# A change to a kernel

A Trainium2 kernel in Tile. Each change is traced through the code before it is run; then its result is given, and at the end why.

## The inputs

From the reference program:

~~~python
D_MODEL = 1024
BATCH = 1
SEQ = 128
DEPTH = 2
DEC_BATCH = 1
DEC_SEQ = 512
PAST_LEN = 128
GRID_W = 64
ROPE_BASE = 10000.0
EPS = 1e-6
Q_BLOCK = 128
CHUNK = 128
D_FF = 4 * D_MODEL
N_MOD = 6
H_A = 4
NOPE_A = 64
ROPE_A = 32
V_A = 64
Q_RANK = 256
KV_RANK = 128
H_B = 4
DH_B = 32
H_C = 8
P_C = 64
N_C = 64
G_C = 2
CONV_K = 5
D_INNER = H_C * P_C
CONV_DIM = D_INNER + 2 * G_C * N_C
SPLIT_SIZES = (Q_RANK, KV_RANK, ROPE_A, H_B * 2 * DH_B, H_B * 2 * DH_B, H_B * 2 * DH_B, D_INNER, CONV_DIM, 2 * H_C)
D_IN_PROJ = sum(SPLIT_SIZES)
MIX_WIDTH = H_A * V_A + H_B * 2 * DH_B + D_INNER
kernel_name = 'hybrid_mla_diff_ssd_flow_step'
~~~

The reference program's inputs, by name, type and shape:

~~~text
x_prompt: float32 [1, 128, 1024]
x_sample: float32 [1, 512, 1024]
cache_mla_ckv: float32 [1, 2, 128, 128]
cache_mla_krope: float32 [1, 2, 128, 32]
cache_diff_k: float32 [1, 2, 128, 4, 64]
cache_diff_v: float32 [1, 2, 128, 4, 64]
state_ssm: float32 [1, 2, 2, 8, 64, 64]
c: float32 [1, 1024]
c_ctx: float32 [1024]
norm1_g: float32 [2, 1024]
norm2_g: float32 [2, 1024]
w_ada: float32 [2, 1024, 6144]
b_ada: float32 [2, 6144]
w_in: float32 [2, 1024, 2480]
w_out: float32 [2, 1024, 1024]
mla_q_norm_g: float32 [2, 256]
mla_kv_norm_g: float32 [2, 128]
w_uq: float32 [2, 256, 384]
w_ukv: float32 [2, 128, 512]
mla_qk_norm_q: float32 [2, 96]
mla_qk_norm_k: float32 [2, 96]
diff_q_norm_g: float32 [2, 32]
diff_k_norm_g: float32 [2, 32]
diff_lq1: float32 [2, 32]
diff_lk1: float32 [2, 32]
diff_lq2: float32 [2, 32]
diff_lk2: float32 [2, 32]
diff_subln_g: float32 [2, 64]
ssm_conv_w: float32 [2, 5, 768]
ssm_conv_b: float32 [2, 768]
ssm_A_log: float32 [2, 2, 8]
ssm_dt_bias: float32 [2, 2, 8]
ssm_D: float32 [2, 8]
ssm_norm_g: float32 [2, 512]
w_ff1: float32 [2, 1024, 4096]
w_ff2: float32 [2, 4096, 1024]
~~~

## The kernel

This version passes the check below. Parts that the changes do not touch are left out, as marked.

~~~python
import contextlib
import math
from contextlib import ExitStack
import numpy as np
import concourse.bass as bass
import concourse.bacc as bacc
import concourse.tile as tile
from concourse import mybir
from concourse.bass_utils import run_bass_kernel_spmd
F32 = mybir.dt.float32
F32R = mybir.dt.float32r
AF = mybir.ActivationFunctionType
ALU = mybir.AluOpType
AX = mybir.AxisListType
PSUM = bass.MemoryType.PSUM
MARK = None
P = 128
D = 1024
KD = D // P
NCTX = 128
NLAT = 512
T = NCTX + NLAT
NT = T // P
HT = T // 2
DEPTH = 2
EPS = 1e-6
D_FF = 4096
GRID_W = 64
H_A, NOPE, ROPE, V_A = 4, 64, 32, 64
QK_A = NOPE + ROPE
H_B, DH = 4, 32
# ... lines 32 to 46 left out
def _units():
# ... lines 48 to 67 left out
    for q in range(4):
        for m in range(8):
            items.append((f"f1_{q}_{m}", 1024))
        for m in range(8):
            items.append((f"f2_{q}_{m}", 1024))
    return items
NW = _table(UNIT, _units())
# ... lines 75 to 81 stand in the diff
    cp = ctx.enter_context(tc.tile_pool(name="cp", bufs=1))
    sp = ctx.enter_context(tc.tile_pool(name="sp", bufs=1))
    wp = ctx.enter_context(tc.tile_pool(name="wp", bufs=3))
    psp = ctx.enter_context(tc.tile_pool(name="psp", bufs=1, space=PSUM))
    dp = ctx.enter_context(tc.tile_pool(name="dp", bufs=1, space=bass.MemoryType.DRAM))
    def mark(s):
        if MARK:
            MARK(nc, s)
    @contextlib.contextmanager
    def after(ins):
        with ExitStack() as st_:
# ... lines 93 to 98 stand in the diff
        return f"{s}_{uid[0]}"
    def size(shape):
        n = 1
        for s in shape[1:]:
            n *= s
        return n
    def G(shape, dt=F32, name="g"):
        assert size(shape) <= GW, shape
        return sp.tile(list(shape), dt, tag="G", name=nm(name), bufs=NG)
    def X(shape, dt=F32, name="t"):
        assert size(shape) <= 648, shape
        return sp.tile(list(shape), dt, tag="X", name=nm(name), bufs=NX)
    def Y(shape, dt=F32, name="t"):
        assert size(shape) <= 512, shape
        return sp.tile(list(shape), dt, tag="Y", name=nm(name), bufs=NXS)
    def S(shape, tag, bufs=2, dt=F32):
        return sp.tile(list(shape), dt, tag=tag, name=nm(tag), bufs=bufs)
    def PA(name="pa"):
        return psp.tile([P, 2, 512], F32, tag="pa", name=nm(name), bufs=2)
    def PB(name="pb"):
        return psp.tile([P, 512], F32, tag="pb", name=nm(name), bufs=3)
    def PF(name="pf"):
        return psp.tile([P, 512], F32, tag="pf", name=nm(name), bufs=1)
# ... lines 122 to 132 stand in the diff
    def weave(need, *more):
        parts = list(need) + list(more)
        while any(p.live for p in need):
            e = min((p for p in parts if p.live), key=lambda p: (p.k + 0.5) / p.n)
            e.step()
    class Lag:
        def __init__(self, n):
            self.n, self.q = n, []
        def add(self, fn):
            self.q.append(fn)
            while len(self.q) > self.n:
                self.q.pop(0)()
# ... lines 145 to 148 left out
    def skewed(gens):
        live, gens = [], list(gens)
# ... lines 151 to 158 left out
    identr = cp.tile([P, P], F32R, name="identr")
    ident, ones = f(identr), f(masksr[:, 4])
    never = cp.tile([P, 2, P], F32R, name="never")
    blk2 = cp.tile([P, 2], F32, name="blk2")
    kinds = cp.tile([P, 13], F32, name="kinds")
    vecs = cp.tile([P, DEPTH, NVEC], F32, name="vecs")
    sc = cp.tile([P, KD, 2], F32, name="sc")
    sct = cp.tile([P, KD, 2], F32, name="sct")
    nc.scalar.dma_start(sc, a["cT"])
    nc.scalar.dma_start(vecs, a["vecs"].rearrange("l p n -> p l n"))
    x = {}
    xsave = dp.tile([P, KD, T], F32, name="xsave")
    def load_x(src, k, q=nc.sync):
# ... lines 172 to 177 stand in the diff
    def V(l, name, i=0, n=1):
        o = VEC[name][0] + i
        return vecs[:, l, o:o + n]
    act.activation(out=sct, in_=sc, func=AF.Tanh, scale=0.5)
    vec.scalar_tensor_tensor(out=sct, in0=sct, scalar=1.0, in1=sc, op0=ALU.add, op1=ALU.mult)
# ... lines 183 to 187 left out
    def raw_weights(l, name):
        off, n = UNIT[name]
        raw = wp.tile([P, SLOT], F32, tag="wr", name=nm("wr"), bufs=NWR)
# ... lines 191 to 193 left out
        hi = wp.tile([P, SLOT], F32R, tag="wh", name=nm("wh"), bufs=NWH)
        lo = wp.tile([P, SLOT], F32R, tag="wl", name=nm("wl"), bufs=NWL)
# ... lines 196 to 201 left out
    class Weights:
        def __init__(self, l, names, ahead, raws={}):
            self.l, self.names, self.ahead, self.raws, self.made = l, names, ahead, raws, {}
            self.pos = 0
# ... lines 206 to 214 left out
        act.copy(out=hi, in_=src)
        vec.tensor_tensor(out=lo, in0=src, in1=f(hi), op=ALU.subtract)
# ... lines 217 to 225 left out
        ps = PA("fm")
# ... lines 227 to 234 left out
    def ada_finish(l, j, ps, ms=slice(0, KD)):
        n = ms.stop - ms.start
        b = V(l, "bada", j * 8 + ms.start, n)
        vec.tensor_tensor(out=mods[l][:, j, ms], in0=ps, in1=b.unsqueeze(2).to_broadcast([P, n, 2]), op=ALU.add)
# ... lines 239 to 247 left out
    act.copy(out=sch[:, :, 0:2], in_=sc)
    act.copy(out=scz[:, :, 0:2], in_=sc)
    vec.tensor_tensor(out=sch[:, :, 2:4], in0=sc, in1=f(sch[:, :, 0:2]), op=ALU.subtract)
    class AdaPE:
        def __init__(self, l, j, on_pool):
            self.l, self.j, self.n, self.raws, self.on_pool = l, j, 0, [], on_pool
# ... lines 254 to 259 left out
        def step(self, n=1):
            for _ in range(n):
# ... lines 262 to 264 left out
                if k == 0:
                    self.ps = PB("adap")
                raw = self.raws[self.n]
                hi, lo = Y([P, 512], F32R, name="wah"), Y([P, 512], F32R, name="wal")
                act.copy(out=hi, in_=raw)
                (pool if self.n in self.on_pool else vec).tensor_tensor(out=lo, in0=raw, in1=f(hi), op=ALU.subtract)
                pe.matmul(self.ps[:4], sch[:, k, :], hi, start=(k == 0), stop=False)
                pe.matmul(self.ps[:4], scz[:, k, :], lo, start=False, stop=(k == KD - 1))
                self.n += 1
                if k == KD - 1:
# ... lines 275 to 281 stand in the diff
            p4 = pt[:, :16].rearrange("p (m q v) -> p m q v", q=2, v=2)
            sm = S([P, 4, 2], "adah", 2)
            act.copy(out=sm, in_=p4[:, :, 1])
            vec.tensor_tensor(out=sm, in0=p4[:, :, 0], in1=sm, op=ALU.add)
            ada_finish(self.l, self.j, sm, slice(4 * h, 4 * h + 4))
# ... lines 287 to 293 stand in the diff
        pt = S([P, 8, 2], "adapt", 2)
        raws = [fetch(0), fetch(1)]
        def columns(qr, acc):
            pp = PB("adad")
            for m in range(2):
                for v in range(2):
                    c = 2 * m + v
                    pe.matmul(pp[:, c:c + 1], acc[:, v, m * P:(m + 1) * P], ones[:, 0:1], start=True, stop=True)
            act.copy(out=pt[:, qr * 2:qr * 2 + 2], in_=pp[:, :4].rearrange("p (m v) -> p m v", v=2))
        lag = []
        for i in range(16):
            qr, k2 = divmod(i, 4)
# ... lines 306 to 312 stand in the diff
                r = raws[i][:, kk]
                for v in range(2):
                    s_ = sc[:, k, v:v + 1]
                    if k == 0:
                        act.activation(out=acc[:, v], in_=r, func=AF.Copy, scale=s_)
                    elif v == 0 or k in ADA_DVE[l]:
                        vec.scalar_tensor_tensor(out=acc[:, v], in0=r, scalar=s_, in1=acc[:, v], op0=ALU.mult, op1=ALU.add)
                    else:
                        t_ = X([P, 256], name="adat")
                        act.activation(out=t_, in_=r, func=AF.Copy, scale=s_)
                        pool.tensor_tensor(out=acc[:, v], in0=acc[:, v], in1=t_, op=ALU.add)
# ... lines 324 to 337 left out
    def ada_rows(items):
        mark("fill")
        row = [[Y([P, 512], name="crow") for _ in range(2)] for _ in range(2)]
        for v in range(2):
            for h in range(2):
                pt = PB("crow")
                for i in range(4):
                    k = 4 * h + i
                    pe.matmul(pt[:, i * P:(i + 1) * P], sc[:, k, v:v + 1].to_broadcast([P, P]), ident, start=True, stop=True)
                act.copy(out=row[v][h], in_=pt)
# ... lines 348 to 354 stand in the diff
        for i, (l, j, m, h) in enumerate(units):
            if m == 0 and h == 0:
                res = S([P, 2, KD, 2], "adares", 2)
            for v in range(2):
                junk = X([P, 512], name="junk")
                sum_ = res[:, h, m, v:v + 1]
                if 2 * h + v in ROWS_POOL:
                    pool.tensor_tensor(out=junk, in0=raws[i], in1=row[v][h], op=ALU.mult)
                    act.activation(out=junk, in_=junk, func=AF.Copy, accum_out=sum_)
                else:
                    vec.scalar_tensor_tensor(out=junk, in0=raws[i], scalar=1.0, in1=row[v][h], op0=ALU.mult, op1=ALU.mult,
                                             accum_out=sum_)
# ... lines 367 to 375 left out
    class Norm:
        def __init__(self, early=True):
            self.zh, self.zl, self.early = [], [], early
        def square(self, k, eng=pool):
            sq = X([P, T], name="nsq")
# ... lines 381 to 401 left out
        def rows(self):
            pss = PB("nss")
            for t in range(NT):
                ts = slice(t * P, (t + 1) * P)
# ... lines 406 to 409 left out
        def spread(self):
            R = S([P, T], "nR", 1)
# ... lines 412 to 428 left out
    def residual(l, j, m, ps, hs=(0, 1)):
        for h, c0, c1, t0, v in PIECES:
# ... lines 431 to 435 left out
    def zhalves(ps, c=0):
        return [(ps[:, 0, c:HT + 2], slice(c, HT + 2)), (ps[:, 1, :HT], slice(HT + 2, T + 2))]
    def first_units(W, names, nrm, then=None, late=None):
        ps = [PA("fm") for _ in names]
# ... lines 440 to 455 left out
        rows = S([P, NROW], "rows", 1)
        nc.sync.dma_start(rows, a["rows"][l])
        return rows
    def mixing(l, nrm, fill, late=None, raws={}):
        scA, scB = QK_A ** -0.5, DH ** -0.5
        W = Weights(l, ["xbc0", "xbc1", "xbc2", "xbc3", "dv0", "dv1", "xbc4", "xbc5"] + ORDER, 0 if late else 1, raws)
        rows = load_rows(l) if l else rows0
        def R(name, i=0, n=None):
            o, m = ROW[name]
            return rows[:, o + i:o + i + (m if n is None else n)]
# ... lines 466 to 471 left out
        def padded(ps, z=None):
# ... lines 473 to 526 left out
        W.ahead = 1
# ... lines 528 to 535 left out
        ps = [PA("fm") for _ in range(2)]
# ... lines 537 to 560 left out
        nlam = S([P, 1], "nlam", 1)
# ... lines 562 to 568 left out
        gsub = S([P, 1], "gsub", 1)
        vec.tensor_scalar(out=gsub, in0=V(l, "gsub"), scalar1=1.0 - lam_init, scalar2=None, op0=ALU.mult)
        pool.tensor_scalar(out=R("qkq"), in0=R("qkq"), scalar1=scA, scalar2=None, op0=ALU.mult)
# ... lines 572 to 590 left out
        tak = tables("qkk", NOPE, "tak")
        def rope_add(out, xin, tabs, t, ng, tmp, eng=vec):
# ... lines 593 to 597 left out
            for pr2 in range(2):
                d0, s0 = 8 * pr2, 8 * (1 - pr2)
# ... lines 600 to 605 left out
        def tm_chunk(names, n, lab):
            for tp in TP:
                ps = PA("tm")
                for i, t in enumerate(tp):
                    mark(lab)
                    ws = [W(x_) for x_ in names]
                    ts = slice(t * P, (t + 1) * P)
# ... lines 613 to 625 left out
        vB = []
        krope = S([P, NT + 1, 32], "krope", 1)
        def gate(ci, names, n):
            lab = f"{l}z"
            for tp, ps in tm_chunk(names, n, lab):
                if tp:
# ... lines 632 to 636 left out
                    if ci == 1:
                        act.copy(out=krope[:, tp[0]:tp[0] + m], in_=ps[:, :m, 256:288])
                        if tp[0] == 0:
                            nc.sync.dma_start(a["o_kr"][l], krope[:, 0])
# ... lines 641 to 643 left out
                    for i, t in enumerate(tp):
                        yh = ys[t][:, ci * 256:(ci + 1) * 256]
                        vec.scalar_tensor_tensor(out=yh, in0=yh, scalar=0.5, in1=th[:, i], op0=ALU.mult, op1=ALU.mult)
                        gates[t] += 1
# ... lines 648 to 664 stand in the diff
                mark(f"{l}xbc")
                if i < 4:
                    j = order[i]
# ... lines 668 to 679 left out
        for _ in parts:
# ... lines 681 to 686 left out
        qB, kB = [], []
        nc.sync.dma_start(krope[:, NT], a["ckr"][l])
        cqf, ckf, rqs = [], [], []
        def dqk(names, tabs, out, key):
            lab = f"{l}dqk"
            for tp, ps in tm_chunk(names, 256, lab):
                if tp:
# ... lines 694 to 697 left out
                    sq = X([P, 2, 256], name="dsq")
                    act.activation(out=sq[:, :m], in_=xn[:, :m], func=AF.Square)
                    ss = S([P, 16], "ss16", 2)
# ... lines 701 to 705 left out
                    xr = G([P, 2, 256], name="dxr")
                    tmp = X([P, 2, 256], name="dtmp")
                    for i, t in enumerate(tp):
                        w = lambda t_: t_[:, i].rearrange("p (g d) -> p g d", d=32)
                        rope_add(w(xr), w(xn), tabs, t, 8, w(tmp))
                        if t == 0 and key:
                            nc.sync.dma_start(a["o_dk"][l], xr[:, 0])
                    if key and m == 1:
                        nc.sync.dma_start(xr[:, 1], a["cdk"][l])
                    out.append(xr)
                yield
        stacks = {}
# ... lines 718 to 748 stand in the diff
            for j in range(3):
                mark(f"{l}cq")
                ps = fm_unit(*W(f"c{j}"), hh, hl)
                cf = G([P, T], name="cqf")
                act.activation(out=v2(cf), in_=ps[:, :, :HT], func=AF.Copy, scale=V(l, "gq", j) if j < 2 else V(l, "gkv"))
                sq = X([P, T], name="csq")
                act.activation(out=v2(sq), in_=ps[:, :, :HT], func=AF.Square)
                (cqf if j < 2 else ckf).append(cf)
                sqs.append(sq)
# ... lines 758 to 760 left out
            for t in range(NT):
                ts = slice(t * P, (t + 1) * P)
# ... lines 763 to 768 left out
            rq = rsqrt(v10, 10)
# ... lines 770 to 774 left out
            pt = PB("ckvT")
# ... lines 776 to 780 left out
        def projections():
            for what in PORDER:
                if what == "z":
                    yield from gate(0, ["z00", "z01"], 256)
                    yield from gate(1, ["z10", "z11"], 288)
                elif what == "dq":
                    yield from dqk(["dq0", "dq1"], tq, qB, False)
                elif what == "dk":
                    yield from dqk(["dk0", "dk1"], tk, kB, True)
                else:
                    yield from lowrank()
        mCh, mCl = [], []
        def ssd():
            lab = f"{l}ssd"
            mark(lab)
            NB = NT * 16
            fl = lambda t_: t_.rearrange("p c h -> p (c h)")
            dt = S([P, NT, 16], "dt", 1)
            tmp = Y([P, 5, NB], name="dtmp")
            e_, s_, s2, ac_ = (tmp[:, i] for i in range(4))
# ... lines 801 to 1049 left out
            pt = PB("yT")
# ... lines 1051 to 1055 left out
            for j in range(4):
                mark(lab)
                pt = PB("yT")
# ... lines 1059 to 1062 left out
        qA, kA, vA = [], {}, []
        def qk_finish(xn, t, gname, tabs, out):
            g = R(gname, 0, NOPE)
            vec.tensor_tensor(out=out[:, :, :NOPE], in0=xn[:, :, :NOPE],
                              in1=g.unsqueeze(1).to_broadcast([P, 4, NOPE]), op=ALU.mult)
            tmp = X([P, 4, 32], name="ropetmp")
            rope_add(out[:, :, NOPE:], xn[:, :, NOPE:], tabs, t, 4, tmp)
        def prep_a():
            lab = f"{l}prepA"
            rq, rq2 = rqs
            wk = G([P, 512], name="wukv")
            nc.sync.dma_start(wk, a["W"][l, :, UNIT["wukv"][0]:UNIT["wukv"][0] + 512])
            wu = []
            for k in range(2):
                wu.append(G([P, 384], name="wuq"))
                o = UNIT["wuq"][0] + k * 384
# ... lines 1079 to 1113 stand in the diff
                for h in range(4):
                    pe.transpose(pt[:QK_A, h * P:(h + 1) * P], xr[:, h], ident)
                kA[t] = G([QK_A, 4, P], name="kA")
                act.copy(out=kA[t], in_=pt[:QK_A].rearrange("p (h t) -> p h t", h=4))
            def query_tile(t):
# ... lines 1119 to 1125 left out
                sq = Y([P, 4, QK_A], name="qsq")
# ... lines 1127 to 1129 left out
                ss = S([P, 4], "ss4", 2)
                vec.tensor_reduce(out=ss, in_=sq, axis=AX.X, op=ALU.add)
                vv = S([P, 4], "vv4", 2)
# ... lines 1133 to 1139 left out
                xr = Y([P, 4, QK_A], name="qxr")
                qk_finish(xq, t, "qkq", taq, xr)
                yield
                mark(lab)
                pt = PF("qaT")
                for h in range(4):
                    pe.transpose(pt[:QK_A, h * P:(h + 1) * P], xr[:, h], ident)
                q_ = G([QK_A, 4, P], name="qA")
                act.copy(out=q_, in_=pt[:QK_A].rearrange("p (h t) -> p h t", h=4))
                qA.append(q_)
            yield from skewed([key_tile(t) for t in (NT, 0, 1, 2, 3, 4)] + [query_tile(t) for t in range(NT)])
# ... lines 1151 to 1175 stand in the diff
                yield
        def pv_ctx(probs, vt, evac, lab):
            mark(lab)
            pt_ = PB("pTc")
            for h in range(4):
                pe.transpose(pt_[:, h * P:(h + 1) * P], probs[h], ident)
            pc_ = Y([P, 512], name="pT")
            act.copy(out=pc_, in_=pt_)
            yield
# ... lines 1185 to 1192 stand in the diff
            mixh[j], mixl[j] = G([P, T], F32R, name="mixh"), G([P, T], F32R, name="mixl")
            for t0, t1 in ((0, 4), (4, 5)):
                pt_ = PB("oT")
                for t in range(t0, t1):
                    pe.transpose(pt_[:, (t - t0) * P:(t - t0 + 1) * P], o[:, t], ident)
                ts = slice(t0 * P, t1 * P)
                src = pt_[:, :(t1 - t0) * P]
                if scale is None:
                    evac_split(mixh[j][:, ts], mixl[j][:, ts], src)
# ... lines 1202 to 1205 left out
        def attention(scores_ctx, scores, make_pv_ctx, make_pv, lab, close=None):
            live = []
            def pvstep(n):
                while n and live:
                    try:
                        next(live[0])
                        n -= 1
                    except StopIteration:
                        live.pop(0)
# ... lines 1215 to 1220 left out
            for h in range(4):
                probs = []
                for qi in range(4):
                    mark(lab)
                    n = len(fins)
                    pr, fin_ = scores(h, qi + 1)
                    fins.append(fin_)
                    probs.append(pr)
                    finish(n)
                    if qi == 0 and prev is not None:
# ... lines 1231 to 1237 stand in the diff
                            cpr = Y([P, 4, P], name="cprob")
                        fins.append(scores_ctx(h, cpr[:, h]))
                        cprobs.append(cpr[:, h])
                    yield
                prev = probs
            finish(len(fins))
            live.append(make_pv_ctx(cprobs))
            pvstep(2)
            if close:
                live.append(close(0))
            live.append(make_pv(3, prev))
            if close:
                live.append(close(1))
            while live:
                pvstep(1)
                yield
        mixh, mixl = {}, {}
        su0 = S([P, NT, H_B], "su0", 1)
# ... lines 1256 to 1303 stand in the diff
            sB = X([P, 2 * NT, 64], name="sB")
            ob = oB[pr_].rearrange("p t (h d) -> p (t h) d", d=64)
            act.activation(out=sB, in_=ob, func=AF.Square)
# ... lines 1307 to 1310 left out
            s0 = su0[:, :, 2 * pr_:2 * pr_ + 2]
            vec.tensor_reduce(out=vs, in_=sB, axis=AX.X, op=ALU.add)
            vec.scalar_tensor_tensor(out=e_, in0=s0, scalar=EPS, in1=s0, op0=ALU.mult, op1=ALU.mult)
# ... lines 1314 to 1321 left out
        def att_a():
            lab = f"{l}attA"
            mark(lab)
            oA = [G([P, NT, 2, 64], name="oA") for _ in range(2)]
            suA = S([P, NT, H_A], "suA", 1)
            def scores_ctx(h, out):
                ps = PB("scAc")
                pe.matmul(ps[:, :P], qA[0][:, h], kA[0][:, h], start=True, stop=True)
                softmax(ps[:, :P], out, False, suA[:, 0, h:h + 1])
                return lambda: None
            def scores(h, q):
# ... lines 1333 to 1339 stand in the diff
                r = S([P, 4], "rsA", 4)
                vec.reciprocal(out=r, in_=suA[:, 0])
                for j in range(2):
                    hs = slice(2 * j, 2 * j + 2)
                    vec.tensor_tensor(out=oA[j][:, 0], in0=po[:, hs], in1=r[:, hs].unsqueeze(2).to_broadcast([P, 2, 64]),
                                      op=ALU.mult)
            def ev(h):
                def go(po):
                    r = S([P, 4], "rsA", 4)
                    vec.reciprocal(out=r, in_=suA[:, 1:, h])
                    vec.tensor_tensor(out=oA[h // 2][:, 1:, h % 2], in0=po, in1=r.unsqueeze(2).to_broadcast([P, 4, 64]),
                                      op=ALU.mult)
                return go
            def close(j):
                mark(lab)
                turned(oA[j].rearrange("p t h d -> p t (h d)"), j)
                yield
            yield from attention(scores_ctx, scores, lambda pr: pv_ctx(pr, vA, ev_ctx, lab),
                                 lambda h, pr: pv(pr, vA, h, ev(h), lab), lab, close)
        def wo1():
            lab = f"{l}wo"
            xsrc = a["xT"] if l == 0 else xsave
            load_x(xsrc, 0)
            for m in range(KD):
                if m + 1 < KD:
                    load_x(xsrc, m + 1)
                for hf in range(2):
                    mark(lab)
                    hi, lo = W(f"wo1_{m}")
                    ps = PF("wo1")
                    ts = slice(hf * HT, (hf + 1) * HT)
                    fm([(ps[:, :HT], ts)], hi, lo, [None] * 2 + [mixh[2], mixh[3]] + mCh, [None] * 2 + [mixl[2], mixl[3]] + mCl,
                       range(2, 8), 2, 7)
                    residual(l, 2, m, ps, (hf,))
                    yield
# ... lines 1375 to 1391 stand in the diff
        while fill.live:
            fill.step()
        nrm2 = Norm()
        for h in range(2):
            for mi in range(4):
# ... lines 1397 to 1399 left out
                ps = PA("wo2")
# ... lines 1401 to 1406 left out
    def sub_all(sub_norm):
        gens = [sub_norm(0), sub_norm(1)]
        for i in range(3):
            for g in gens:
# ... lines 1411 to 1417 stand in the diff
    ADA_DVE = ((1, 4, 7), (1, 4, 7))
    CONV_POOL = ()
# ... lines 1420 to 1426 stand in the diff
    def feed_forward(l, nrm, fill):
        names = []
        for q in range(4):
            names += [f"f1_{q}_{m}" for m in range(8)] + [f"f2_{q}_{m}" for m in range(8)]
        W = Weights(l, names, 1)
        nxt = Norm()
        mark(f"{l}ff")
        ready = first_units(W, names[:2], nrm)
        for q in range(4):
            uh, ul = [], []
            for m in range(8):
                mark(f"{l}ff")
                ps = ready.pop(0) if ready else fm_unit(*W(f"f1_{q}_{m}"), nrm.zh, nrm.zl, zhalves)
                t_, b = nrm.out(ps)
# ... lines 1441 to 1490 left out
    act.copy(out=identr, in_=id_)
# ... lines 1492 to 1506 left out
        act.copy(out=masksr[:, 0:4, :], in_=mk)
# ... lines 1508 to 1579 left out
    gsub = np.concatenate([i["diff_subln_g"]] * 2, axis=1)[:, :, None]
    arr["vecs"] = c_(np.concatenate([fm(i["norm1_g"]), fm(i["norm2_g"]), fm(i["b_ada"]), fm(i["mla_q_norm_g"]),
                                     fm(i["mla_kv_norm_g"]), cw, fm(i["ssm_conv_b"]), gsub, fm(i["ssm_norm_g"])], axis=2))
    row = np.concatenate([i["mla_qk_norm_q"], i["mla_qk_norm_k"], i["diff_q_norm_g"], i["diff_k_norm_g"],
                          i["diff_lq1"], i["diff_lk1"], i["diff_lq2"], i["diff_lk2"],
                          i["ssm_A_log"].reshape(DEPTH, 16), i["ssm_dt_bias"].reshape(DEPTH, 16), i["ssm_D"]], axis=1)
# ... lines 1586 to 1607 left out
    for name, shape in OUTS.items():
# ... lines 1609 to 1617 left out
~~~

## The check

Each version is built for the chip and then run in the instruction-level simulator with its race detector on. The run must end, and the outputs must be finite and agree with the reference within bounds. A version can fail by a data race, a semaphore race, a deadlock, NaN or inf, wrong values, a read of memory that it has not written, or a refusal by the build. The simulator fills memory that was never written with NaN and refuses most reads of bytes that still belong to an earlier tile. Tile gives a tile its slot at its first write; tiles of one tag take their slots in the order in which the code first writes them, while other ready work may be reordered; a deadlock over slots is found when the kernel is built.

## Change 1, to the kernel above

~~~diff
--- before.py
+++ after.py
@@ -75,7 +75,7 @@
 SLOT = 1152
 GW = T + 2
 ADA_T = [(0, 5)] + [(1, j) for j in (1, 0, 2, 3, 4, 5)]
-NG, NX, NXS = 44, 6, 7
+NG, NX, NXS = 43, 7, 9
 NWR, NWH, NWL = 2, 3, 2
 def build(nc, tc, a, ctx):
     vec, act, pool, pe = nc.vector, nc.scalar, nc.gpsimd, nc.tensor
@@ -93,6 +93,8 @@
             for i_ in ins:
                 st_.enter_context(tc.issue_after(i_.ins))
             yield
+    def ahead(n):
+        return tc.high_priority(offset=n) if n else contextlib.nullcontext()
     uid = [0]
     def nm(s):
         uid[0] += 1
@@ -122,11 +124,12 @@
     def f(ap):
         return ap.bitcast(F32)
     class Part:
-        def __init__(self, gen, n):
-            self.gen, self.n, self.k, self.live = gen, n, 0, True
+        def __init__(self, gen, n, front=0):
+            self.gen, self.n, self.k, self.live, self.front = gen, n, 0, True, front
         def step(self):
             try:
-                next(self.gen)
+                with ahead(self.front):
+                    next(self.gen)
                 self.k += 1
             except StopIteration:
                 self.live = False
@@ -172,6 +175,9 @@
         x[k] = G([P, T], name="x")
         q.dma_start(x[k], src[:, k])
     pool.memset(ones, 1.0)
+    shifts = [cp.tile([P, 4, 97], F32R, name=f"shifts{i}") for i in range(2)]
+    for s_ in shifts:
+        pool.memset(f(s_), 0.0)
     mhalf = cp.tile([P, 32], F32, name="mhalf")
     pool.memset(mhalf, -0.5)
     M_LF, M_LB, M_SF, M_SB = range(4)
@@ -275,7 +281,7 @@
                     self.half(h)
         def half(self, h):
             pt = PB("adat")
-            row = wp.tile([P, 2, 256], F32, tag="wc", name=nm("adarow"), bufs=2).rearrange("p k c -> p (k c)")[:4]
+            row = X([4, 512], name="adarow")
             act.copy(out=row, in_=self.ps[:4])
             for m in range(4):
                 pe.transpose(pt[:, 4 * m:4 * m + 4], row[:, m * P:(m + 1) * P], ident[:4, :4])
@@ -287,7 +293,7 @@
     def ada_dve(l, j):
         def fetch(i):
             qr, k2 = divmod(i, 4)
-            raw = wp.tile([P, 2, 256], F32, tag="wa", name=nm("wa"), bufs=3)
+            raw = Y([P, 2, 256], name="wa")
             nc.sync.dma_start(raw, a["w_ada"][k2 * 256:(k2 + 1) * 256, j * 1024 + qr * 256:j * 1024 + (qr + 1) * 256]
                               .rearrange("(k p) c -> p k c", p=P))
             return raw
@@ -306,7 +312,7 @@
             if k2 == 0:
                 if len(lag) == 2:
                     columns(*lag.pop(0))
-                acc = wp.tile([P, 2, 256], F32, tag="wc", name=nm("wc"), bufs=2)
+                acc = Y([P, 2, 256], name="wc")
                 lag.append((qr, acc))
             for kk in range(2):
                 k = 2 * k2 + kk
@@ -348,7 +354,7 @@
         units = [(l, j, m, h) for l, j in items for m in range(KD) for h in range(2)]
         def fetch(i):
             l, j, m, h = units[i]
-            raw = wp.tile([P, 512], F32, tag="wa", name=nm("wa"), bufs=3)
+            raw = Y([P, 512], name="wa")
             nc.sync.dma_start(raw, a["w_adaT"][ADA_T.index((l, j)), m, :, h * 512:(h + 1) * 512])
             return raw
         raws = [fetch(0), fetch(1)]
@@ -648,17 +654,20 @@
                 yield
         def values():
             lab = f"{l}dv"
-            vB.extend(G([P, 2, 256], name="vB") for _ in range(3))
+            vB.extend(G([P, 2, H_B, 65], name="vB") for _ in range(3))
+            for v_ in vB:
+                pool.memset(v_[:, :, :, 64:65], 1.0)
+            heads = lambda t_: t_.rearrange("p t (h d) -> p t h d", d=64)
             for tp, ps in tm_chunk(["dv0", "dv1"], 272, lab):
                 if tp:
                     m, t0 = len(tp), tp[0]
                     vec.tensor_tensor(out=dtr[:, t0:t0 + m], in0=ps[:, :m, 256:272],
                                       in1=R("dtb").unsqueeze(1).to_broadcast([P, m, 16]), op=ALU.add)
-                    act.copy(out=vB[t0 // 2][:, :m], in_=ps[:, :m, :256])
+                    act.copy(out=vB[t0 // 2][:, :m, :, :64], in_=heads(ps[:, :m, :256]))
                     if t0 == 0:
-                        nc.sync.dma_start(a["o_dv"][l], vB[0][:, 0])
+                        nc.sync.dma_start(a["o_dv"][l].rearrange("p (h d) -> p h d", d=64), vB[0][:, 0, :, :64])
                 yield tp
-            nc.sync.dma_start(vB[2][:, 1], a["cdv"][l])
+            nc.sync.dma_start(vB[2][:, 1, :, :64], a["cdv"][l].rearrange("p (h d) -> p h d", d=64))
         def convs():
             order = (2, 3, 0, 1) if late else (0, 1, 2, 3)
             for i in range(6):
@@ -718,31 +727,62 @@
         def stack():
             lab = f"{l}attB"
             lag = Lag(1)
+            def boxed(src, t, h, key, box, i):
+                sv = src[t // 2][:, t % 2, h * 64:(h + 1) * 64].rearrange("p (m d) -> p m d", m=2)
+                s1, s2 = (32, 64) if key else (64, 32)
+                b3 = box[:, i, :, :96].rearrange("p m (r d) -> p m r d", r=3)
+                pool.tensor_copy(out=b3[:, :, 0:s1 // 32 + 1:s1 // 32], in_=sv.unsqueeze(2).to_broadcast([P, 2, 2, 32]))
+                BOX.tensor_tensor(out=box[:, i, :, s2:s2 + 32], in0=sv, in1=f(box[:, i, :, 0:32]), op=ALU.subtract)
             for h in range(H_B):
                 for i in range(3):
-                    for key, src in ((1, kB), (0, qB)):
+                    mark(lab)
+                    box = X([P, 2, 2, 97], F32R, name="box")
+                    pool.memset(f(box[:, :, :, 96:97]), 1.0)
+                    for t in range(2):
+                        boxed(kB, 2 * i + t, h, True, box, t)
+                    def keys(h=h, i=i, box=box):
                         mark(lab)
-                        n = 1 if i == 2 and not key else 2
-                        box = X([P, 2, 2, 96], F32R, name="box")
-                        sv = src[i].rearrange("p t (g d) -> p t g d", d=32)
-                        s1, s2 = (32, 64) if key else (64, 32)
-                        for t in range(n):
-                            sv = src[i][:, t, h * 64:(h + 1) * 64].rearrange("p (m d) -> p m d", m=2)
-                            pool.tensor_copy(out=box[:, t].rearrange("p m (r d) -> p m r d", r=3)[:, :, 0:s1 // 32 + 1:s1 // 32],
-                                     in_=sv.unsqueeze(2).to_broadcast([P, 2, 2, 32]))
-                            vec.tensor_tensor(out=box[:, t, :, s2:s2 + 32], in0=sv, in1=f(box[:, t, :, 0:32]), op=ALU.subtract)
-                        def later(h=h, i=i, key=key, n=n, box=box):
-                            mark(lab)
-                            pt = PB("stkT")
-                            for m in range(2):
-                                for t in range(n):
-                                    c = (2 * m + t) * P
-                                    pe.matmul(pt[:96, c:c + P], box[:, t, m], identr, start=True, stop=True)
-                            st_ = G([96, 2, 2, P], F32R, name="stk")
-                            act.copy(out=st_[:, :, :n], in_=pt[:96].rearrange("p (m t c) -> p m t c", m=2, t=2)[:, :, :n])
-                            stacks[h, key, i] = st_
-                        lag.add(later)
+                        pt = PB("stkT")
+                        for m in range(2):
+                            for t in range(2):
+                                c = (2 * m + t) * P
+                                pe.matmul(pt[:97, c:c + P], box[:, t, m], identr, start=True, stop=True)
+                        st_ = G([97, 2, 2, P], F32R, name="stk")
+                        act.copy(out=st_, in_=pt[:97].rearrange("p (m t c) -> p m t c", m=2, t=2))
+                        stacks[h, 1, i] = st_
+                    lag.add(keys)
+                    yield
+                boxes = {}
+                for ts in ((0, 1), (2, 3), (4,)):
+                    mark(lab)
+                    box = X([P, 2, 2, 96], F32R, name="box")
+                    for i, t in enumerate(ts):
+                        boxed(qB, t, h, False, box, i)
+                        boxes[t] = box[:, i]
+                    if ts[0] < 4:
                         yield
+                def queries(m, h=h, boxes=boxes):
+                    mark(lab)
+                    pt = PB("stkT")
+                    for t in range(1, NT):
+                        pe.matmul(pt[:96, (t - 1) * P:t * P], boxes[t][:, m], identr, start=True, stop=True)
+                    st_ = G([97, 512], F32R, name="stq")
+                    act.copy(out=st_[:96], in_=pt[:96])
+                    stacks[h, 0, m] = st_
+                def queries_ctx(h=h, boxes=boxes):
+                    mark(lab)
+                    pt = PB("stkT")
+                    for m in range(2):
+                        pe.matmul(pt[:96, m * P:(m + 1) * P], boxes[0][:, m], identr, start=True, stop=True)
+                    st_ = Y([96, 2, P], F32R, name="stqc")
+                    act.copy(out=st_, in_=pt[:96, :256].rearrange("p (m c) -> p m c", m=2))
+                    stacks[h, 0, 2] = st_
+                lag.add(lambda q_=queries: q_(0))
+                yield
+                lag.add(lambda q_=queries: q_(1))
+                yield
+                lag.add(queries_ctx)
+                yield
             yield from lag.flush()
         def lowrank():
             sqs = []
@@ -1079,35 +1119,55 @@
                 nc.sync.dma_start(wu[k], a["W"][l, :, o:o + 384])
             ckc = X([P, P], name="ckc")
             nc.sync.dma_start(ckc, a["cckvT"][l])
-            vA.extend(G([P, 2, 256], name="vA") for _ in range(3))
+            vA.extend(G([P, 2, H_A, 64], name="vA") for _ in range(3))
+            mark(lab)
+            krr = S([P, NT + 1, 32], "krr", 1)
+            krs = S([P, NT + 1], "krs", 1)
+            tmp = X([P, NT + 1, 32], name="krtmp")
+            lat = slice(1, NT)
+            pool.tensor_tensor(out=tmp, in0=krope, in1=krope, op=ALU.mult)
+            vec.tensor_reduce(out=krs, in_=tmp, axis=AX.X, op=ALU.add)
+            vec.tensor_scalar(out=krs, in0=krs, scalar1=1.0 / QK_A, scalar2=EPS, op0=ALU.mult, op1=ALU.add)
+            for t in (0, NT):
+                pool.tensor_tensor(out=krr[:, t], in0=krope[:, t], in1=tak[0][:, 0], op=ALU.mult)
+            tmp = X([P, NT - 1, 32], name="krtmp")
+            halfs = lambda t_: t_.rearrange("p t (h e) -> p t h e", h=2)
+            pool.tensor_tensor(out=krr[:, lat], in0=krope[:, lat], in1=tak[0][:, lat], op=ALU.mult)
+            for p2_ in range(2):
+                d_, s_ = slice(8 * p2_, 8 * p2_ + 8), slice(8 - 8 * p2_, 16 - 8 * p2_)
+                pool.tensor_tensor(out=halfs(tmp)[:, :, :, d_], in0=halfs(krope[:, lat])[:, :, :, s_],
+                                   in1=halfs(tak[1][:, lat])[:, :, :, d_], op=ALU.mult)
+            pool.tensor_tensor(out=krr[:, lat], in0=krr[:, lat], in1=tmp, op=ALU.add)
+            pool.tensor_tensor(out=R("qkq", 0, NOPE), in0=R("qkq", 0, NOPE), in1=R("qkk", 0, NOPE), op=ALU.mult)
+            yield
             def key_tile(t):
                 mark(lab)
                 ps = PF("kva")
                 pe.matmul(ps, ckf[0][:, t * P:(t + 1) * P] if t < NT else ckc, wk[:, :512], start=True, stop=True)
                 p4 = ps.rearrange("p (h d) -> p h d", h=4)
-                kc = Y([P, 4, QK_A], name="kcat")
-                vf = vA[t // 2][:, t % 2].rearrange("p (h d) -> p h d", h=4)
-                pool.tensor_copy(kc[:, :, NOPE:], krope[:, t].unsqueeze(1).to_broadcast([P, 4, 32]))
+                kc = Y([P, 4, NOPE], name="kcat")
+                vf = vA[t // 2][:, t % 2]
                 if t < NT:
-                    act.activation(out=kc[:, :, :NOPE], in_=p4[:, :, :NOPE], func=AF.Copy, scale=rq[:, 5 + t:6 + t])
+                    act.activation(out=kc, in_=p4[:, :, :NOPE], func=AF.Copy, scale=rq[:, 5 + t:6 + t])
                     act.activation(out=vf, in_=p4[:, :, NOPE:], func=AF.Copy, scale=rq[:, 5 + t:6 + t])
                 else:
-                    act.copy(out=kc[:, :, :NOPE], in_=p4[:, :, :NOPE])
+                    act.copy(out=kc, in_=p4[:, :, :NOPE])
                     act.copy(out=vf, in_=p4[:, :, NOPE:])
-                sq = Y([P, 4, QK_A], name="ksq")
+                sq = Y([P, 4, NOPE], name="ksq")
                 act.activation(out=sq, in_=kc, func=AF.Square)
                 yield
                 mark(lab)
                 ss = S([P, 4], "ss4", 2)
                 vec.tensor_reduce(out=ss, in_=sq, axis=AX.X, op=ALU.add)
                 vv = S([P, 4], "vv4", 2)
-                vec.tensor_scalar(out=vv, in0=ss, scalar1=1.0 / QK_A, scalar2=EPS, op0=ALU.mult, op1=ALU.add)
+                vec.tensor_scalar(out=vv, in0=ss, scalar1=1.0 / QK_A, scalar2=krs[:, t:t + 1], op0=ALU.mult, op1=ALU.add)
                 r = rsqrt(vv, 4)
                 yield
                 mark(lab)
-                vec.tensor_tensor(out=kc, in0=kc, in1=r.unsqueeze(2).to_broadcast([P, 4, QK_A]), op=ALU.mult)
                 xr = Y([P, 4, QK_A], name="kxr")
-                qk_finish(kc, 0 if t == NT else t, "qkk", tak, xr)
+                vec.tensor_tensor(out=xr[:, :, :NOPE], in0=kc, in1=r.unsqueeze(2).to_broadcast([P, 4, NOPE]), op=ALU.mult)
+                pool.tensor_tensor(out=xr[:, :, NOPE:], in0=krr[:, t].unsqueeze(1).to_broadcast([P, 4, 32]),
+                                   in1=r.unsqueeze(2).to_broadcast([P, 4, 32]), op=ALU.mult)
                 yield
                 mark(lab)
                 pt = PF("kaT")
@@ -1151,25 +1211,28 @@
         KT = [2, 3, 4, 5, 1]
         def softmax(ps_view, ov, two, su):
             nb = S([P, 1], "nb", 4)
-            vec.tensor_reduce(out=nb, in_=ps_view, axis=AX.XY if two else AX.X, op=ALU.max, negate=True)
-            act.activation(out=ov, in_=ps_view, func=AF.Exp, bias=nb, accum_out=su)
+            with ahead(A_MAX):
+                vec.tensor_reduce(out=nb, in_=ps_view, axis=AX.XY if two else AX.X, op=ALU.max, negate=True)
+            with ahead(A_EXP):
+                act.activation(out=ov, in_=ps_view, func=AF.Exp, bias=nb, accum_out=su)
         def pv(probs, vt, h, evac, lab):
             pc_ = [None] * 5
             for i in range(6):
                 mark(lab)
                 if i < 5:
                     pt_ = PB("pT")
-                    for q in range(4):
-                        pe.transpose(pt_[:, q * P:(q + 1) * P], probs[q][:, i * P:(i + 1) * P], ident)
-                    pc_[i] = Y([P, 512], name="pT")
-                    act.copy(out=pc_[i], in_=pt_)
+                    with ahead(A_PT):
+                        for q in range(4):
+                            pe.transpose(pt_[:, q * P:(q + 1) * P], probs[q][:, i * P:(i + 1) * P], ident)
+                        pc_[i] = Y([P, 512], name="pT")
+                        act.copy(out=pc_[i], in_=pt_)
                 if i:
                     if i == 1:
                         po = PB("po")
                     kt = KT[i - 1]
                     for q in range(4):
                         pe.matmul(po[:, q * 64:(q + 1) * 64], pc_[i - 1][:, q * P:(q + 1) * P],
-                                  vt[kt // 2][:, kt % 2, h * 64:(h + 1) * 64],
+                                  vt[kt // 2][:, kt % 2, h],
                                   start=(i == 1 and q == 0), stop=(i == 5 and q == 3))
                 if i == 5:
                     evac(po[:, :256].rearrange("p (t d) -> p t d", d=64))
@@ -1185,8 +1248,7 @@
             mark(lab)
             po = PB("poc")
             for h in range(4):
-                pe.matmul(po[:, h * 64:(h + 1) * 64], pc_[:, h * P:(h + 1) * P], vt[0][:, 0, h * 64:(h + 1) * 64],
-                          start=True, stop=True)
+                pe.matmul(po[:, h * 64:(h + 1) * 64], pc_[:, h * P:(h + 1) * P], vt[0][:, 0, h, :64], start=True, stop=True)
             evac(po[:, :256].rearrange("p (h d) -> p h d", d=64))
             yield
         def turned(o, j, scale=None):
@@ -1231,7 +1293,7 @@
                         live.append(make_pv(h - 1, prev))
                         pvstep(1 if len(live) > 1 else 0)
                     else:
-                        pvstep((1, 2, 1, 2)[qi])
+                        pvstep(PVS[qi])
                     if qi == 1:
                         mark(lab)
                         if h == 0:
@@ -1256,48 +1318,101 @@
         def diff_combine(pr0, pr1, t, h, su1):
             s0 = su0[:, t, h:h + 1]
             r = S([P, 1], "rs2", 4)
-            vec.reciprocal(out=r, in_=su1)
-            vec.scalar_tensor_tensor(out=r, in0=r, scalar=nlam, in1=s0, op0=ALU.mult, op1=ALU.mult)
-            vec.tensor_scalar(out=pr1, in0=pr1, scalar1=r, scalar2=None, op0=ALU.mult)
-            pool.tensor_tensor(out=pr0, in0=pr0, in1=pr1, op=ALU.add)
+            with ahead(A_CMB):
+                vec.reciprocal(out=r, in_=su1)
+                vec.scalar_tensor_tensor(out=r, in0=r, scalar=nlam, in1=s0, op0=ALU.mult, op1=ALU.mult)
+                vec.tensor_scalar(out=pr1, in0=pr1, scalar1=r, scalar2=None, op0=ALU.mult)
+                pool.tensor_tensor(out=pr0, in0=pr0, in1=pr1, op=ALU.add)
         oB = []
         def att_b():
             lab = f"{l}attB"
             oB.extend(G([P, NT, P], name="oB") for _ in range(2))
+            units = [(h, m) for h in range(H_B) for m in range(2)]
             def pair(o):
                 return o.rearrange("p t (h d) -> p t h d", d=64)
-            def need(h):
+            def shift(u):
+                h, m = units[u]
                 while (h, 0, 2) not in stacks:
                     p_stack.step()
-            def maps(h, t, ps2, pr):
+                q_ = stacks[h, 0, m]
+                w = lambda q: q_[:96, q * P:(q + 1) * P]
+                keys = lambda i: stacks[h, 1, i][:96, m].rearrange("p t c -> p (t c)")
+                nb = S([P, 2, 4], "nb4", 2)
+                for j in range(2):
+                    mark(lab)
+                    ps = PA("scB")
+                    for q in range(2):
+                        for c, k_ in ((0, keys(1)), (256, keys(2))):
+                            pe.matmul(ps[:, q, c:c + 256], w(2 * j + q), k_, start=True, stop=True)
+                    vec.tensor_reduce(out=nb[:, 0, 2 * j:2 * j + 2], in_=ps, axis=AX.X, op=ALU.max, negate=True)
+                    yield
+                mark(lab)
+                ps = PB("scBr")
+                for q in range(4):
+                    pe.matmul(ps[:, q * P:(q + 1) * P], w(q), keys(0)[:, P:], start=True, stop=True)
+                vec.tensor_reduce(out=nb[:, 1], in_=ps.rearrange("p (q c) -> p q c", q=4), axis=AX.X, op=ALU.max, negate=True)
+                sh = shifts[u % 2]
+                vec.tensor_tensor(out=sh[:, :, 96], in0=nb[:, 0], in1=nb[:, 1], op=ALU.min)
+                yield
+                mark(lab)
+                pr = PB("shB")
+                for q in range(4):
+                    pe.matmul(pr[:97, q * P:(q + 1) * P], sh[:, q], identr, start=True, stop=True)
+                act.copy(out=q_[96:97], in_=pr[96:97])
+                yield
+            def context(h, out):
+                ps = PB("scBc")
+                for m in range(2):
+                    pe.matmul(ps[:, m * P:(m + 1) * P], stacks[h, 0, 2][:, m], stacks[h, 1, 0][:96, m, 0], start=True, stop=True)
+                pr = [out, X([P, P], name="cprob1")]
                 su1 = S([P, 1], "su2", 4)
                 for m in range(2):
-                    softmax(ps2[m], pr[m], False, su1 if m else su0[:, t, h:h + 1])
-                return lambda: diff_combine(pr[0], pr[1], t, h, su1)
-            def scores_ctx(h, out):
-                ps = PA("scBc")
-                for m in range(2):
-                    pe.matmul(ps[:, m, :P], stacks[h, 0, 0][:, m, 0], stacks[h, 1, 0][:, m, 0], start=True, stop=True)
-                return maps(h, 0, [ps[:, m, :P] for m in range(2)], [out, X([P, P], name="cprob1")])
-            def scores(h, q):
-                need(h)
-                pr = [G([P, T], name="prob"), X([P, T], name="prob1")]
-                ps2 = []
-                for m in range(2):
-                    ps = PA("scB").rearrange("p h t -> p (h t)")
-                    w = stacks[h, 0, q // 2][:, m, q % 2]
-                    for c, k_ in ((0, stacks[h, 1, 1][:, m]), (256, stacks[h, 1, 2][:, m]), (512, stacks[h, 1, 0][:, m, 1:2])):
-                        k_ = k_.rearrange("p t c -> p (t c)")
-                        pe.matmul(ps[:, c:c + k_.shape[-1]], w, k_, start=True, stop=True)
-                    ps2.append(ps[:, :T])
-                return pr[0], maps(h, q, ps2, pr)
+                    softmax(ps[:, m * P:(m + 1) * P], pr[m], False, su1 if m else su0[:, 0, h:h + 1])
+                diff_combine(pr[0], pr[1], 0, h, su1)
+            def joined(h, po):
+                mark(lab)
+                o4 = po[:, :, :260].rearrange("p m (q d) -> p m q d", d=65)
+                r = S([P, 4], "rB", 4)
+                s0 = su0[:, 1:, h]
+                act.copy(out=s0, in_=o4[:, 0, :, 64])
+                vec.reciprocal(out=r, in_=o4[:, 1, :, 64])
+                vec.scalar_tensor_tensor(out=r, in0=r, scalar=nlam, in1=s0, op0=ALU.mult, op1=ALU.mult)
+                t_ = X([P, 4, 64], name="oB1")
+                vec.tensor_tensor(out=t_, in0=o4[:, 1, :, :64], in1=r.unsqueeze(2).to_broadcast([P, 4, 64]), op=ALU.mult)
+                vec.tensor_tensor(out=pair(oB[h // 2])[:, 1:, h % 2], in0=o4[:, 0, :, :64], in1=t_, op=ALU.add)
+            cpr = Y([P, 4, P], name="cprob")
+            for _ in shift(0):
+                yield
+            for u, (h, m) in enumerate(units):
+                nxt = shift(u + 1) if u + 1 < len(units) else iter(())
+                if m == 0:
+                    po = PA("poB")
+                pts = [None] * 5
+                for i in range(6):
+                    mark(lab)
+                    if i < 5:
+                        kt = KT[i]
+                        ps = PB("scBT")
+                        pe.matmul(ps, stacks[h, 1, kt // 2][:, m, kt % 2], stacks[h, 0, m], start=True, stop=True)
+                        pts[i] = Y([P, 512], name="pT")
+                        act.activation(out=pts[i], in_=ps, func=AF.Exp)
+                    if i:
+                        kt = KT[i - 1]
+                        for q in range(4):
+                            pe.matmul(po[:, m, q * 65:(q + 1) * 65], pts[i - 1][:, q * P:(q + 1) * P], vB[kt // 2][:, kt % 2, h],
+                                      start=(i == 1 and q == 0), stop=(i == 5 and q == 3))
+                    if i in SHB:
+                        next(nxt, None)
+                    if i == 3 and m == 1:
+                        mark(lab)
+                        context(h, cpr[:, h])
+                    yield
+                if m == 1:
+                    joined(h, po)
             def ev_ctx(po):
                 for j in range(2):
                     act.copy(out=pair(oB[j])[:, 0], in_=po[:, 2 * j:2 * j + 2])
-            def ev(h):
-                return lambda po: act.copy(out=pair(oB[h // 2])[:, 1:, h % 2], in_=po)
-            yield from attention(scores_ctx, scores, lambda pr: pv_ctx(pr, vB, ev_ctx, lab),
-                                 lambda h, pr: pv(pr, vB, h, ev(h), lab), lab)
+            yield from pv_ctx([cpr[:, h] for h in range(H_B)], vB, ev_ctx, lab)
         def sub_norm(pr_):
             lab = f"{l}attB"
             mark(lab)
@@ -1333,7 +1448,8 @@
                 p_ = G([P, T], name="prob")
                 ps = PA("scA").rearrange("p h t -> p (h t)")
                 for i, kt in enumerate(KT):
-                    pe.matmul(ps[:, i * P:(i + 1) * P], qA[q][:, h], kA[kt][:, h], start=True, stop=True)
+                    with ahead(A_SCA):
+                        pe.matmul(ps[:, i * P:(i + 1) * P], qA[q][:, h], kA[kt][:, h], start=True, stop=True)
                 softmax(ps[:, :T], p_, False, suA[:, q, h:h + 1])
                 return p_, lambda: None
             def ev_ctx(po):
@@ -1375,17 +1491,17 @@
         def pace(n):
             fill.k, fill.n = 0, n
         pace(FILL[0])
-        ps_ssd, ps_proj = Part(ssd(), N_SSD), Part(projections(), N_PROJ)
+        ps_ssd, ps_proj = Part(ssd(), N_SSD, A_SSD), Part(projections(), N_PROJ)
         weave([ps_proj], ps_ssd, fill)
-        p_b, p_pa = Part(att_b(), N_ATTB), Part(prep_a(), N_PREP)
+        p_b, p_pa = Part(att_b(), N_ATTB, A_ATTB), Part(prep_a(), N_PREP, A_PREP)
         ps_ssd.k, ps_ssd.n = 0, N_TAIL
-        p_stack = Part(stack(), N_STACK)
+        p_stack = Part(stack(), N_STACK, A_STACK)
         while (0, 0, 2) not in stacks:
             p_stack.step()
         pace(FILL[1])
         weave([p_b, p_pa, ps_ssd], p_stack, fill)
-        p_s = Part(sub_all(sub_norm), 28)
-        p_a, p_w = Part(att_a(), N_ATTA), Part(wo1(), N_WO1)
+        p_s = Part(sub_all(sub_norm), N_SUB, A_SUB)
+        p_a, p_w = Part(att_a(), N_ATTA, A_ATTA), Part(wo1(), N_WO1)
         pace(FILL[2])
         weave([p_s], p_a, fill)
         weave([p_a, p_w], fill)
@@ -1411,7 +1527,9 @@
                 next(g)
                 yield
     N_TAIL = 16
-    FF0, FF1, FF2 = (1, 1, 1, 1, 1, 1, 1, 1), (1, 0, 1, 0, 1, 0, 1, 0), range(8)
+    FF0 = (1, 1, 1, 1, 1, 1, 1, 1)
+    FF1 = (1, 0, 1, 0, 1, 0, 1, 0)
+    FF2 = range(8)
     AP1, AP0 = (1, 4), ()
     FILL = (.01, 9, 18)
     ROWS_POOL = (1, 2)
@@ -1420,7 +1538,28 @@
     ON_POOL = {f"xbc{j}" for j in range(2, 6)} | {"dv0", "dv1"}
     LATE = (0, 0, 0, 0, 2, 4, 5, 5)
     N_STACK = 48
-    N_SSD, N_PROJ, N_ATTB, N_PREP, N_ATTA, N_WO1 = 34, 28, 24, 56, 24, 16
+    N_SSD = 34
+    N_PROJ = 28
+    N_ATTB = 24
+    N_PREP = 56
+    N_ATTA = 24
+    N_WO1 = 16
+    N_SUB = 28
+    A_MAX = 0
+    A_EXP = 0
+    A_SCB = 0
+    A_SCA = 0
+    A_PT = 0
+    A_CMB = 0
+    A_ATTB = 0
+    A_PREP = 0
+    A_STACK = 0
+    A_ATTA = 0
+    A_SUB = 0
+    A_SSD = 0
+    SHB = (0, 1, 2, 4)
+    BOX = vec
+    PVS = (1, 2, 1, 2)
     PORDER = ("dq", "c", "dk", "z")
     names_of = {"z": ["z00", "z01", "z10", "z11"], "dq": ["dq0", "dq1"], "dk": ["dk0", "dk1"], "c": ["c0", "c1", "c2"]}
     ORDER = [n for w in PORDER for n in names_of[w]] + [f"wo1_{m}" for m in range(8)] + ["wo2_0", "wo2_1"]
~~~

### Trace

1. Hunks in order.
- Ring sizes: G 44→43, X 6→7, Y 7→9. `ahead` and `Part.front` added; every `A_*` is 0, so a null context results.
- `shifts`: two F32R [P,4,97] constants, zeroed through `f(s_)`.
- `adarow` moves to X; `wa` and `wc` move to Y.
- `values`: `vB` becomes [P,2,4,65] with a ones column.
- `stack`: key boxes 97 wide, key stacks [97,2,2,P], query stacks [97,512] in G, context queries in Y.
- `prep_a`: shared `krr`, `krs`; gain `qkk` folded into `qkq`.
- `pv`, `pv_ctx`: new indexing of `vt`.
- `att_b`: transposed scores, `shift`, `context`, `joined`; tags pa, pb, X, Y.
- Constants split; `SHB`, `BOX`, `PVS` new.

2. SBUF per partition. G slot 642×4 = 2568 B before padding, one fewer. X gains one slot, at most 2592 B. Y gains two of 2048 B. Tags `wa` (3×2048) and `wc` (2×2048) vanish: −10240 B. New: `shifts` 2×1552, `krr` 768, small tags under 250. Net is about −2 KiB. The asserts hold: `vB` 520, `stk` 512, `box` 388 elements.

3. Legality. `pool.memset(f(box[:, :, :, 96:97]), 1.0)` and all `krr` work on the pool touch SBUF only. `joined` reads PSUM once per vector instruction: `in0=o4[:, 0, :, :64], in1=t_`, with `t_` in X. `act.copy(out=q_[96:97], in_=pr[96:97])` starts at partition 96, a quadrant start, on both sides. `vec.tensor_tensor(out=sh[:, :, 96], ...)` writes F32R as `lo` does in `evac_split`; the zeroing goes through the F32 view onto a matmul operand, and how the builder treats that is not printed. Matmul `scBT` has K=97, N=512 F32R on both operands: one bank.

4. Who writes first? Key box: copies to r=0,1, the low part at 64:96, ones at 96; queries hi, lo, hi; the products give hi·hi + lo·hi + hi·lo. `kB[2][:, 1]` is the cache tile written by `cdk`. `q_[96:97]` is written in the fourth step of `shift`. Steps are consumed at i in (0,1,2,4): j=0, j=1, `scBr`, `shB`; four yields, four `next` calls, so row 96 is written before unit u+1 reads it. `vB[:, :, :, 64:65]` is set for all three tiles; `vB[2][:, 1, :, :64]` comes from `cdv`. `krope[:, NT]` is loaded before `prep_a`. `su0[:, 0, h]` comes from `context`, `su0[:, 1:, h]` from `joined`. All reads have writers.

5. Values. Shift keys: stacks 1 and 2 hold tiles 2,3,4,5; `keys(0)[:, P:]` is tile 1; this equals `KT`. min of the negated maxima is −max. The F32R rounding of the shift is common to numerator and ones-column sum and cancels. `joined` gives o0 + nlam·s0/s1·o1, the form of `diff_combine`. In `prep_a`, mean square = ss/96 + krs, with EPS inside `krs`; the `qkk` nope gain moves onto `qkq`, which `qk_finish` reads later. Whether `tak[1]` has the layout used is in left-out lines.

6. PSUM flags. `po[:, m, q*65:(q+1)*65]` ends at column 260 of bank m. `start` only at i=1, q=0. The Trainium skill, PSUM — Partial Sum Buffer, allows exactly this: first flag on the first matmul in the bank, later groups on disjoint columns overwrite. m=1 starts in the other bank and leaves m=0 intact.

7. Tag pa, bufs=2. Order: `shift(0)` scB, scB; unit 0: `po` allocated, `shift(1)` j=0 scB first written at i=0, `po` written at i=1, then j=1 scB. `po` holds one slot through unit 1, where `shift(2)` makes two more scB. Tile takes slots from a free pool, so these rotate through the other slot, each freed by its `tensor_reduce`. At unit 2, i=0 scB, then the new `po` after `joined` has released the old. Does the interleaved `ssd` tail hold a pa tile across a yield? Those lines are left out. From the printed lines two slots suffice.

8. Tag pb, bufs=3. `scBT`, `scBr`, `shB`, `scBc`, `stkT` are each read in the step that writes them. `AdaPE.ps` may hold one. Room remains.

9. Tag X, 7 slots, in `stack`. At the start of the query part the last key box is pending in `lag`; three query boxes follow: 4 live. `queries(0)` runs at the second add, `queries(1)` at the third, `queries_ctx` at the next head's first key box: 2 live there. `ckc` is read by the first key tile; `krtmp` ends in its step. `cprob1`, `oB1` are short. 4 plus transients stays within 7.

10. Tag Y, 9 slots, during `weave([p_b, p_pa, ps_ssd], p_stack, fill)`. `cpr` is first written in `context(0)`, at unit 1, and held to `pv_ctx`: 1. `pts`: 2. `stqc` for head h lives until `context(h)`. `att_b` yields 4+48+2 = 54 times with n=24; `stack` yields 8 per head with n=48. So `att_b` advances at half the rate of `stack` and soon falls behind in fraction. `stack` emits stqc h at about its step 8h+9, fraction (8h+9)/48 counting the pre-steps: 0.19, 0.35, 0.52, 0.67. `context(0)` is at `att_b` step 14, fraction 0.58; `context(1)` at step 26, fraction 1.08. At fraction 0.67–1.0: stqc 1,2,3 live, `cpr`, two `pts`: 6. Before 0.58: stqc 0,1,2, two `pts`: 5.

11. `prep_a` in the same window, n=56. Each `key_tile` holds `kc`, `sq` across the first yield, `kc` across the second, `xr` across the third. With skewed tiles one stage apart that is up to 2+1+1 = 4 at yields, if `skewed` starts a new tile each round; its body is left out. Eleven tiles of four stages are 44 stage steps; if each is a yield, key tiles run to fraction about 0.45, query tiles to 0.8. Query tiles hold `qsq`, `qxr`, and `xq` of unprinted tag: 2 without `xq`, more with it. At 0.67–0.8: 6 plus 2 or more is 8 or more; a `pts` pair is only 1 held across a yield, since `pts[i-1]` is consumed in step i, which lowers the held count to 5 plus one transient. The fill now also takes Y: `wa` 2–3, `wc` up to 2, with `crow` 4 in Y already. Which fill runs under `FILL[1]` is left out, as are most of the Y tiles of `ssd`. The printed count reaches the limit region but does not show 10.

12. Tag G, 43 slots. By fraction 0.67 all stacks are made: 12 key and 8 query tiles, 20, against 24 before; `prob` tiles of B are gone. Pressure is lower by more than the one slot removed.

13. Weighing. No unwritten read, flag fault or illegal operand shows in the printed lines. The open risk is a build-time slot cycle on Y, where `stqc`, `cpr` and the moved ada tiles now share 9 slots, and next on pa while `po` is held for two units; neither is certain from what is printed. The riskiest new access is `stacks[h, 0, m]` read with 97 rows, closed by `act.copy(out=q_[96:97], in_=pr[96:97])` at i=4 of the preceding unit. The forecast is a pass, with deadlock the main alternative.

Verdict before the run: it passes the check (chance of passing: 57 in 100).

### Result

The version deadlocked.

~~~text
DeadlockException: Deadlock detected!
Tile gsub_2144_11011 (needed by I-11012, InstTensorScalarPtr from kernel.py::576) is waiting for a slot of tag 'gsub' of pool 'sp' (bufs=1); all of that tag's slots are held by gsub_211_889.
Tile rows_2080_10643 (needed by I-10644, InstDMACopy from kernel.py::463) is waiting for a slot of tag 'rows' of pool 'sp' (bufs=1); all of that tag's slots are held by rows_18_138.
Tile wr_1118_4923 (needed by I-4924, InstDMACopy from kernel.py::197) is waiting for a slot of tag 'wr' of pool 'wp' (bufs=2); all of that tag's slots are held by wr_1070_4672, wr_1087_4765.
Tile wh_1088_4767 (needed by I-4769, InstTensorCopy from kernel.py::205) is waiting for a slot of tag 'wh' of pool 'wp' (bufs=3); all of that tag's slots are held by wh_1065_4625, wh_1071_4674, wh_513_2584.
Tile wl_1072_4675 (needed by I-4677, InstTensorTensor from kernel.py::206) is waiting for a slot of tag 'wl' of pool 'wp' (bufs=2); all of that tag's slots are held by wl_1066_4626, wl_514_2585.
Tile qaT_787_3601 (needed by I-3602, InstMatmult from kernel.py::1206) is waiting for a slot of tag 'pf' of pool 'psp' (bufs=1); all of that tag's slots are held by qa_784_3594.
Tile xq_785_3597 (needed by I-3598, InstTensorCopy from kernel.py::1185) is waiting for a slot of tag 'Y' of pool 'sp' (bufs=9); all of that tag's slots are held by cprob_580_2880, qxr_768_3534, stqc_681_3226, stqc_741_3439, wa_778_3574, wa_780_3582, wc_657_3145, wc_732_3408, xq_752_3480.
Tile scBT_803_3655 (needed by I-3656, InstMatmult from kernel.py::1396) is waiting for a slot of tag 'pb' of pool 'psp' (bufs=3); all of that tag's slots are held by stkT_789_3608, stkT_793_3627, stkT_798_3642.
If the tiles on a line above must be live at the same time, raise bufs= for their tag or give some of them another tag.
  line 1754, in kernel: nc = program(arrays)
  line 1749, in program: with tile.TileContext(nc, schedule_with_timeline_sim=True) as tc, ExitStack() as ctx:
~~~

## Trying a fix

Tag Y holds `cprob_580`, `qxr_768`, two `stqc`, two `wa`, two `wc` and `xq_752`: nine. `xq_785` waits, so `qa_784` keeps pf from `qaT_787`. The next G tile, likely `qA`, precedes stack tiles in code order, so three `stkT` likely keep pb from `scBT_803` and later `columns`. The change moved `wa`, `wc` and `stqc` into Y, while N_ATTB = 24 paces 54 yields, so contexts come late. The repair here cuts Y demand. `stqc` fits the unused 128 columns of the two `stq` tiles, whose G slots are 642 wide; N_ATTB = 54 retires heads sooner. One `shifts` tile instead of two pays 1552 B towards a tenth Y slot of 2048 B.

~~~diff
--- before.py
+++ after.py
@@ -76,5 +76,5 @@
 GW = T + 2
 ADA_T = [(0, 5)] + [(1, j) for j in (1, 0, 2, 3, 4, 5)]
-NG, NX, NXS = 43, 7, 9
+NG, NX, NXS = 43, 7, 10
 NWR, NWH, NWL = 2, 3, 2
 def build(nc, tc, a, ctx):
@@ -176,5 +176,5 @@
         q.dma_start(x[k], src[:, k])
     pool.memset(ones, 1.0)
-    shifts = [cp.tile([P, 4, 97], F32R, name=f"shifts{i}") for i in range(2)]
+    shifts = [cp.tile([P, 4, 97], F32R, name="shifts0")]
     for s_ in shifts:
         pool.memset(f(s_), 0.0)
@@ -767,6 +767,6 @@
                     for t in range(1, NT):
                         pe.matmul(pt[:96, (t - 1) * P:t * P], boxes[t][:, m], identr, start=True, stop=True)
-                    st_ = G([97, 512], F32R, name="stq")
-                    act.copy(out=st_[:96], in_=pt[:96])
+                    st_ = G([97, 640], F32R, name="stq")
+                    act.copy(out=st_[:96, :512], in_=pt[:96])
                     stacks[h, 0, m] = st_
                 def queries_ctx(h=h, boxes=boxes):
@@ -775,7 +775,7 @@
                     for m in range(2):
                         pe.matmul(pt[:96, m * P:(m + 1) * P], boxes[0][:, m], identr, start=True, stop=True)
-                    st_ = Y([96, 2, P], F32R, name="stqc")
-                    act.copy(out=st_, in_=pt[:96, :256].rearrange("p (m c) -> p m c", m=2))
-                    stacks[h, 0, 2] = st_
+                    for m in range(2):
+                        act.copy(out=stacks[h, 0, m][:96, 512:640], in_=pt[:96, m * P:(m + 1) * P])
+                    stacks[h, 0, 2] = True
                 lag.add(lambda q_=queries: q_(0))
                 yield
@@ -1352,5 +1352,5 @@
                     pe.matmul(ps[:, q * P:(q + 1) * P], w(q), keys(0)[:, P:], start=True, stop=True)
                 vec.tensor_reduce(out=nb[:, 1], in_=ps.rearrange("p (q c) -> p q c", q=4), axis=AX.X, op=ALU.max, negate=True)
-                sh = shifts[u % 2]
+                sh = shifts[0]
                 vec.tensor_tensor(out=sh[:, :, 96], in0=nb[:, 0], in1=nb[:, 1], op=ALU.min)
                 yield
@@ -1359,10 +1359,11 @@
                 for q in range(4):
                     pe.matmul(pr[:97, q * P:(q + 1) * P], sh[:, q], identr, start=True, stop=True)
-                act.copy(out=q_[96:97], in_=pr[96:97])
+                act.copy(out=q_[96:97, :512], in_=pr[96:97])
                 yield
             def context(h, out):
                 ps = PB("scBc")
                 for m in range(2):
-                    pe.matmul(ps[:, m * P:(m + 1) * P], stacks[h, 0, 2][:, m], stacks[h, 1, 0][:96, m, 0], start=True, stop=True)
+                    pe.matmul(ps[:, m * P:(m + 1) * P], stacks[h, 0, m][:96, 512:640], stacks[h, 1, 0][:96, m, 0],
+                              start=True, stop=True)
                 pr = [out, X([P, P], name="cprob1")]
                 su1 = S([P, 1], "su2", 4)
@@ -1394,5 +1395,5 @@
                         kt = KT[i]
                         ps = PB("scBT")
-                        pe.matmul(ps, stacks[h, 1, kt // 2][:, m, kt % 2], stacks[h, 0, m], start=True, stop=True)
+                        pe.matmul(ps, stacks[h, 1, kt // 2][:, m, kt % 2], stacks[h, 0, m][:, :512], start=True, stop=True)
                         pts[i] = Y([P, 512], name="pT")
                         act.activation(out=pts[i], in_=ps, func=AF.Exp)
@@ -1541,5 +1542,5 @@
     N_SSD = 34
     N_PROJ = 28
-    N_ATTB = 24
+    N_ATTB = 54
     N_PREP = 56
     N_ATTA = 24
~~~

The two `stqc` holders leave Y and a tenth slot is added, so `xq_785` and the next score tile find room. The space balance stays below the passing kernel's. The first `stq` tile lives until `context`, one G slot for longer, but quicker heads release stacks earlier. Left-out Y users in `ssd` and the fill, and the forced steps of `stack`, could still close a cycle on Y, X or pb. Chance of passing: 60 in 100.

The patched version passed the check.

The pass confirms that these edits together clear the slot cycle; no hunk was tested alone, and the patched version was not run on a chip. "moved `wa`, `wc` and `stqc` into Y" is wrong for `stqc`, a new tile. The drain of `qa_784` and the G link rest partly on left-out lines. The patch cures the fault for the check, and gives up the second `shifts` buffer and the old pacing. `wa`, `wc` and `cprob` still share Y.

## Why change 1 failed

The rule comes from the check and the message: a tile gets its slot at its first write, tiles of one tag are first written in code order, and `bufs=9` is the limit. Before the change `wa` and `wc` had five private slots, and the context queries stood in the G stacks, so none of them could hold a Y slot that `prep_a` or the attention needed.

On a chip. The build stops while the instructions are being ordered, so no program exists and nothing reaches a chip.

The trace in hindsight. Step 11 went wrong: "The printed count reaches the limit region but does not show 10." It named `wa` and `wc` but never added them, treating the fill as unknown. The printed `pace(FILL[1])` sets n=9 in this weave. The printed `ada_dve` keeps two `acc` tiles in `lag` and starts with two `raws`, so it adds 4 Y tiles if it is the fill. With the 5 held tiles of step 11 that is 9 before the query tiles of `prep_a` and any transient tile. `ada_rows`, with four `crow` and two `wa`, is worse. The message lists two `wa` and two `wc` among the holders and no `crow`, so `ada_dve` was the fill there. Step 2 counted the vanished `wa` and `wc` bytes, but not that five private slots were replaced by two Y slots.

Step 10 counts the 54 yields rightly, and "advances at half the rate" holds per step, but "soon falls behind in fraction" is false: the weave steps the part with the lowest fraction and so keeps fractions level, as the later figures of that step assume. Its formula (8h+9)/48 gives 0.69, not 0.67, for the last head. Step 8, "Room remains", fails in the message. Step 13 did name the Y cycle as the first open risk; without the fill's tiles in the count it still forecast a pass.

To carry over. When a change folds private pool tags into a shared ring or adds tiles that live across many yields, add up the tiles that every woven generator, filler included, holds at once. Compare the slots removed with the slots added before calling the ring sufficient.
